# A change to a kernel

A Trainium2 kernel in raw Bass. Each change is traced through the code before it is run; then its result is given, and at the end why.

## The inputs

From the reference program:

~~~python
D_MODEL = 1024
BATCH = 1
SEQ = 512
DEPTH = 1
PLE_DIM = 256
D_MIX = D_MODEL
W_GRP = D_MIX // 4
N_HEADS_GRP = 4
HEAD_DIM = W_GRP // N_HEADS_GRP
GMLP_CHUNK = 128
RGLRU_CONV = 4
RGLRU_C = 8.0
HGRN_CHUNK = 64
POOL_WINDOWS = (2, 4, 8, 16)
D_FF = 2816
FFN_CONV = 3
EPS = 1e-6
COLS_A = 2 * W_GRP
COLS_B = 2 * W_GRP
COLS_C = 4 * W_GRP
COLS_D = W_GRP
OFF_B = COLS_A
OFF_C = OFF_B + COLS_B
OFF_D = OFF_C + COLS_C
D_PROJ = OFF_D + COLS_D
DEPTH_2 = 2
HEAD_DIM_2 = 64
ATTN_Q_HEADS = 8
ATTN_KV_HEADS = 2
ATTN_GROUP = ATTN_Q_HEADS // ATTN_KV_HEADS
ATTN_WIDTH = ATTN_Q_HEADS * HEAD_DIM_2
ATTN_KV_WIDTH = ATTN_KV_HEADS * HEAD_DIM_2
WINDOW = 128
ATTN_BLOCK = 128
RWKV_HEADS = 8
RWKV_WIDTH = RWKV_HEADS * HEAD_DIM_2
DECAY_LORA = 64
ICLR_LORA = 64
GATE_LORA = 128
RWKV_SIZES = (RWKV_WIDTH, RWKV_WIDTH, RWKV_WIDTH, DECAY_LORA, ICLR_LORA, GATE_LORA)
RWKV_COLS = sum(RWKV_SIZES)
RWKV_LN_EPS = 64e-5
RET_HEADS = 8
RET_WIDTH = RET_HEADS * HEAD_DIM_2
RET_CHUNK = 128
def setup_inputs(seed=0):
    out = dict(first_inputs(seed))
    for name, value in second_inputs(seed + 1).items():
        if name != "x":
            out[name + "_2"] = value
    return out
def setup_inputs(seed=0):
    import zlib
    import numpy as np
    out = dict(_drawn_inputs(seed))
    spreads = {}
    factors = {'a_ln_g': 8.0,
     'a_ln_b': 7.787,
     'b_ba': 8.0,
     'b_bx': 8.0,
     'c_norm_g': 5.286,
     'norm2_g': 2.71,
     'norm3_g': 26.327,
     'attn_q_norm_g_2': 8.0,
     'attn_k_norm_g_2': 8.0,
     'attn_sinks_2': 147.906,
     'rwkv_w2_2': 8.0,
     'rwkv_a0_2': 3.614,
     'rwkv_k_k_2': 7.183,
     'rwkv_k_a_2': 5.912,
     'rwkv_lnx_g_2': 6.065,
     'rwkv_lnx_b_2': 5.984,
     'norm2_g_2': 2.706}
    for name, (base, spread) in spreads.items():
        noise = np.random.default_rng([zlib.crc32(name.encode()), seed]).standard_normal(out[name].shape)
        drawn = base * np.exp(spread * noise) if base else spread * noise
        out[name] = jnp.asarray(drawn.astype(out[name].dtype))
    for name, factor in factors.items():
        out[name] = (out[name] * factor).astype(out[name].dtype)
    return out
~~~

## The kernel

This version passes the check below. Parts that the changes do not touch are left out, as marked.

~~~python
from contextlib import ExitStack
import numpy as np
import concourse.bass as bass
from concourse import mybir
F32, F32R, U32 = mybir.dt.float32, mybir.dt.float32r, mybir.dt.uint32
ACT, ALU = mybir.ActivationFunctionType, mybir.AluOpType
AX = mybir.AxisListType
P = 128
T = 512
NT = T // P
D = 1024
DC = D // P
# ... lines 13 to 20 left out
B1_IN, X_OUT, O_PAIRS, PE_PAIRS = 9, 4, 24, 8
FFN_PAIRS = sum(PARTS) + X_OUT * len(PARTS)
B1_PAIRS = B1_IN + 2 * X_OUT + FFN_PAIRS + PE_PAIRS
# ... lines 24 to 58 left out
    lev = [(i[:, None] // (2 * m) == i[None, :] // (2 * m)) & (i[:, None] % (2 * m) < m) & (i[None, :] % (2 * m) >= m)
           for m in (1, 2, 4, 8, 16, 32, 64)]
# ... lines 61 to 80 left out
def build(nc, dram, out):
    ctx = ExitStack()
    with ctx:
# ... lines 84 to 132 left out
        z_at, _ = place("z_at", (6, T), offset=rw_at + 2 * C4)
# ... lines 134 to 170 left out
        an = {}
        for name, shape in (("v", (2, P)), ("s", (2, 4, 2 * P)), ("pT", (8, 2, P)), ("o", (4, P)), ("mx", (8,)),
                            ("nm", (8,)), ("sum", (8,)), ("es", (8,))):
            an[name], _ = place("an_" + name, shape)
        at[0] = max(end_rt, at[0])
        an["k"], _ = place("an_k", (2, P + T))
        assert at[0] <= 229376, at[0]
        at[0] = mixer
        an["rs"], _ = place("an_rs", (4, T))
        an["sq"], _ = place("an_sq", (5, T))
        assert at[0] <= end_rt, at[0]
        acc = [ctx.enter_context(nc.psum_tensor(f"acc{s}", [P, T], F32)) for s in range(2)]
        bank = [ctx.enter_context(nc.psum_tensor(f"bank{s}", [P, T], F32)) for s in range(6)]
# ... lines 184 to 194 left out
        y_ready, x_in, squared = sem("y_ready"), [sem(f"x_in{c}") for c in range(DC)], sem("squared")
# ... lines 196 to 203 left out
        s2 = {n: sem("rw_" + n) for n in (
            "z", "lora_in", "wa", "sig", "kks", "L", "exp", "nrm_in", "nrm", "rn", "root", "kh", "ops", "tr", "tok",
            "sc", "scev", "g1", "tl", "y", "yi", "g", "xt", "gev", "w", "wev", "au", "auev", "tq", "tev", "qev", "dd", "y0", "st",
            "yo", "gd", "ysq", "yvar", "yroot", "gate", "done")}
        s3 = {n: sem("rt_" + n) for n in (
            "z", "sw", "vT", "rot", "sc", "st", "ktr", "kz", "vt", "o", "rev", "osb", "osum", "root", "silu", "done")}
        s4 = {n: sem("an_" + n) for n in (
            "sq", "ss", "root", "kn", "kc", "sc", "mx", "p", "pn", "pT", "pTe", "o", "done")}
# ... lines 212 to 225 left out
        def _(sp):
# ... lines 227 to 246 left out
            load(B1_IN - 2, ("w1_in", "w1_in"), I + 2, from_pair=2); I += B1_IN
# ... lines 248 to 253 left out
            load(PE_PAIRS, ("w1_pg", "w1_pe"), I); I += PE_PAIRS
            with sp.Fori(0, LAYERS) as l:
# ... lines 256 to 261 left out
                sp.wait_ge(s2["done"], l * NT + NT)
# ... lines 263 to 275 left out
        def _(pool):
# ... lines 277 to 301 left out
            split(B1_IN, (DC, DC), 0)
# ... lines 303 to 309 left out
            split_pair((4, 4), B1_IN)
# ... lines 311 to 317 left out
            split_pair((4, 4), B1_IN + 1)
# ... lines 319 to 333 left out
            split_pair((4, 4), B1_IN + 2)
# ... lines 335 to 352 left out
            split_pair((4, 4), B1_IN + 3)
            split(X_OUT, (4, 4), B1_IN + X_OUT)
            I = ffn_split(B1_IN + 2 * X_OUT)
            split(PE_PAIRS, (DC, 2), I)
# ... lines 357 to 390 left out
        def _(pe):
# ... lines 392 to 396 left out
            def slot(s, I, a, chunks, early=False):
                hi, lo = a
                if early:
                    pe.wait_ge(w_half[s], I + 1)
                else:
                    pe.wait_ge(w_split[s], I + 2)
                pe.wait_ge(acc_free[s], I + 1)
                pe.sem_inc(pe_turn, 1)
                n = len(chunks)
                for m, v in ((0, hi), (0, lo), (1, hi)):
                    w = (w_hi, w_lo)[m]
                    if early and m == 1:
                        pe.wait_ge(w_split[s], I + 2)
                        pe.sem_inc(pe_turn, 1)
                    for k, c in enumerate(chunks):
                        last = mm(acc[s][:], w[:, s, k * P:(k + 1) * P], v[:, c, :], v is hi and m == 0 and k == 0, m == 1 and k == n - 1)
                    if v is lo:
                        last.then_inc(hi_done[s], 1)
                last.then_inc(slot_done[s], 1)
# ... lines 416 to 429 left out
            def normed(pairs, I, count, stat):
                late(0, I, xg, full, xg_ready, count)
                stats(stat)
                slot(1, I, xg, full)
# ... lines 434 to 439 left out
            def hid_slots(I, n, count, ahead=0):
                if not ahead:
                    late(0, I, hid, range(n), hid_ready, count)
                    slot(1, I, hid, range(n))
# ... lines 444 to 462 left out
            def slots(pairs, I0, a, chunks):
                with pe.Fori(0, pairs) as i:
                    for s in range(2):
                        slot(s, I0 + i, a, chunks)
            xg, hid, yy, em = (xg_hi, xg_lo), (hid_hi, hid_lo), (y_hi, y_lo), (emb_hi, emb_lo)
            y1, y2, four = (y1_hi, y1_lo), (y2_hi, y2_lo), range(4)
# ... lines 469 to 487 left out
            slot(1, 0, xg, full)
            def pair(i):
                for s in range(2):
                    slot(s, i, xg, full)
# ... lines 492 to 521 left out
            pair(7)
            itok = z[:, 16:18, :].rearrange("p (s t) c -> p s (t c)", s=1)[:, 0, :].rearrange("p (n c) -> p n c", n=NT)
            count = 0
            for lev in range(8):
                pe.wait_ge(s1["qk"], lev + 1)
                for half in range(2):
                    if count >= 12:
                        pe.wait_ge(s1["sca"], count - 11)
                    elif count >= 2:
                        pe.wait_ge(s1["scev"], count - 1)
                    elif count == 0:
                        pe.wait_ge(s1["gel"], 1)
                    for tile in range(2):
                        for j in range(2):
                            for p in range(2):
                                sl = slice((2 * half + tile) * P, (2 * half + tile + 1) * P)
                                r = slice(p * HD, (p + 1) * HD)
                                kk, qq = (m1[("tc", "th")[lev % 2]], m1[("tb", "tg")[lev % 2]]) if lev < 7 else (m1["te"], z[:, 6:8, :])
                                last = mm(bank[2 * (count % 2) + p][:, (2 * tile + j) * P:(2 * tile + j + 1) * P],
                                          kk[r, j, sl], qq[r, j, sl], True, True)
                    last.then_inc(s1["sc"], 1)
                    count += 1
                if lev == 0:
                    pe.wait_ge(s1["z"], 7)
# ... lines 546 to 556 stand in the diff
                    for n in range(NT - 1):
                        for j in range(2):
# ... lines 559 to 564 stand in the diff
                        for j in range(2):
                            last = mm(bank[4 + n // 2][:, (2 * (n % 2) + j) * P:(2 * (n % 2) + j + 1) * P], states(n)[:, j * P:(j + 1) * P],
                                      itok[:, n, j * P:(j + 1) * P], True, True)
                    last.then_inc(s1["kv"], 1)
            pe.wait_ge(s1["st"], NT - 1)
            pe.wait_ge(s1["qe"], 1)
            for j in range(2):
                for n in range(1, NT):
                    sl = slice(n * P, (n + 1) * P)
                    mm(bank[4 + j][:, sl], states(n - 1)[:, j * P:(j + 1) * P], z[:, 14 + j, sl], n == 1, False, True)
            pe.wait_ge(s1["scev"], 12)
            pe.wait_ge(s1["sca"], 4)
            for j in range(2):
                for n in range(NT):
                    for p in range(2):
                        h = 2 * j + p
                        last = mm(bank[4 + j][p * HD:(p + 1) * HD, n * P:(n + 1) * P], itok[:, n, h * HD:(h + 1) * HD],
                                  att[:, n // 2, p, 2 * (n % 2) + j, :], False, True, True)
                last.then_inc(s1["os"], 1)
            pe.wait_ge(s1["pool"], 1)
            for j in range(2):
                last = mm(bank[2 + j][:], K["dw"][:, j, :], z[:, 12 + j, :], True, True)
            last.then_inc(s1["dwy"], 1)
            for j in range(2):
# ... lines 589 to 591 left out
            late(0, B1_IN + X_OUT, yy, rest, y_ready, 4, (2, 3, 0, 1))
            slot(1, B1_IN + X_OUT, yy, rest)
            slots(X_OUT - 1, B1_IN + X_OUT + 1, yy, rest)
            I = feed_forward(B1_IN + 2 * X_OUT, 0, DC, 2, 10)
            late(0, I, xg, full, xg_ready, 2 * DC)
            stats(3)
            slot(1, I, em, range(2))
            with pe.Fori(1, PE_PAIRS) as i:
                slot(0, I + i, xg, full, early=True)
                slot(1, I + i, em, range(2), early=True)
            stats(4)
            with pe.Fori(0, LAYERS) as l:
                I = B1_PAIRS + l * LAYER_PAIRS
                def after(name, j, k, per):
                    pe.wait_ge(s2[name], l * 4 * per + j * per + k)
                    pe.sem_inc(pe_turn, 1)
# ... lines 608 to 776 left out
                slot(1, I, xg, full)
                with pe.Fori(1, 3) as i:
                    for s in range(2):
                        slot(s, I + i, xg, full)
# ... lines 781 to 785 left out
                with pe.Fori(3, 6) as i:
                    for s in range(2):
                        slot(s, I + i, xg, full)
                for k in range(3, -1, -1):
                    sums(0, k)
                with pe.Fori(6, RW_PAIRS) as i:
                    for s in range(2):
                        slot(s, I + i, xg, full)
# ... lines 794 to 797 left out
                def query_sums(i):
                    pe.wait_ge(s4["sq"], AT_PAIRS * l + i + 1)
                    pe.sem_inc(pe_turn, 1)
                    for c in range(2 * i, 2 * i + 2):
                        last = head_sums(bank[c][:], an["sq"][:, c, :])
                    last.then_inc(s4["ss"], 1)
                def key_sums():
                    pe.wait_ge(s4["sq"], AT_PAIRS * l + AT_PAIRS)
                    pe.sem_inc(pe_turn, 1)
                    head_sums(bank[4][:], an["sq"][:, 4, :])
                    for n in range(NT):
                        last = nc.tensor.transpose(bank[5][:, n * P:(n + 1) * P], z_at[:, 5, n * P:(n + 1) * P], K["ident"][:])
                    last.then_inc(s4["ss"], 1)
                slot(0, I, xg, full)
                slot(1, I, xg, full)
                variance(3)
                slot(0, I + 1, xg, full)
                slot(1, I + 1, xg, full)
                query_sums(0)
                slot(0, I + 2, xg, full)
                after("done", 3, 1, 1)
                query_sums(1)
                slot(1, I + 2, xg, full)
                I = I + AT_PAIRS
                pe.wait_ge(s4["root"], AT_PAIRS * l + 1)
                pe.sem_inc(pe_turn, 1)
                pe.wait_ge(s2["done"], l * NT + NT)
# ... lines 825 to 828 left out
                def after(sems, name, n, k=1, per=1):
                    pe.wait_ge(sems[name], (l * NT + n) * per + k)
                    pe.sem_inc(pe_turn, 1)
# ... lines 832 to 835 left out
                def values(n):
                    if n == 0:
                        pe.wait_ge(s4["root"], AT_PAIRS * l + AT_PAIRS)
# ... lines 839 to 842 left out
                def attend(n):
                    after(s4, "kc", n)
                    for j in range(4):
                        for p in range(2):
                            r = slice(p * HD, (p + 1) * HD)
                            last = mm(bank[2 * p + j // 2][:, (j % 2) * 2 * P:(j % 2 + 1) * 2 * P], z_at[r, j, n * P:(n + 1) * P],
                                      an["k"][r, j // 2, n * P:(n + 2) * P], True, True)
                    last.then_inc(s4["sc"], 1)
                rotate(0)
                for n in range(NT):
# ... lines 853 to 858 left out
                    else:
                        slot(0, F, xg, full)
# ... lines 861 to 870 left out
                    slot(1, F, y1, four)
# ... lines 872 to 884 left out
                    slot(0, F + 1, xg, full)
                    after(s3, "osb", n)
                    head_sums(bank[4][:], rt["sq"][:].rearrange("p a b -> p (a b)")).then_inc(s3["osum"], 1)
                    if n < NT - 1:
                        rotate(n + 1)
                        values(n + 1)
                    else:
                        after(s3, "rev", NT)
                        attend(0)
                    slot(1, F + 1, y1, four)
                I = O + 2 * NT
                for n in range(NT):
                    F = I + 2 * n
                    slot(0, F, xg, full)
                    if n == 0:
                        pe.wait_ge(s3["done"], l * NT + NT)
                        pe.sem_inc(pe_turn, 1)
                    slot(1, F, y2, four)
                    slot(0, F + 1, xg, full)
                    for p in range(2):
                        after(s4, "pn", n, p + 1, 2)
                        for j in range(4):
                            for b in range(2):
                                last = nc.tensor.transpose(bank[2 * p + j // 2][:, (2 * (j % 2) + b) * P:(2 * (j % 2) + b + 1) * P],
                                                           an["s"][:, p, j, b * P:(b + 1) * P], K["ident"][:])
                        last.then_inc(s4["pT"], 1)
                    slot(1, F + 1, y2, four)
                    after(s4, "pTe", n)
                    if n < NT - 1:
                        attend(n + 1)
                    for h in range(8):
                        j, p = h // 2, h % 2
                        kv = h // 4
                        for b in range(2):
                            last = mm(bank[4][p * HD:(p + 1) * HD, j * P:(j + 1) * P], an["v"][:, b, kv * HD:(kv + 1) * HD],
                                      an["pT"][:, 4 * p + j, b, :], b == 0, b == 1)
                    last.then_inc(s4["o"], 1)
                I = I + 2 * NT
                slot(0, I, xg, full)
                pe.wait_ge(s4["done"], l * NT + NT)
                pe.sem_inc(pe_turn, 1)
                slot(1, I, y1, four)
                with pe.Fori(1, DC) as j:
                    slot(0, I + j, xg, full)
                    slot(1, I + j, y1, four)
                I = I + DC
                hid0 = FFC + l * (DC + FFC)
                hid_slots(I, DC, hid0); I = I + X_OUT
                feed_forward(I, hid0 + DC, DC * (2 * l + 4), 2 * l + 6)
        @block.vector
        def _(dve):
            v = nc.vector
            for s in range(2):
                dve.sem_inc(acc_free[s], 1)
            def tt(o, a, b, op=ALU.mult):
                return v.tensor_tensor(o, a, b, op)
            def done(s, I):
# ... lines 942 to 953 left out
            def add_to_x(I0, rounds=None, final=False):
                def low_half(j):
                    dve.wait_ge(hi_ready, rounds + j + 1)
                    tt(sumsq[:], sumsq[:], bank[2 + j % 2][:], ALU.add)
                    tt(xg_lo[:, j, :], bank[j % 2][:], bits(xg_hi[:, j, :]), ALU.subtract).then_inc(xg_ready, 1)
                if rounds is not None:
                    v.memset(sumsq[:], 0.0)
                for j in range(DC):
                    done(j % 2, I0 + j // 2)
# ... lines 963 to 966 left out
                    if rounds is not None:
                        dve.sem_inc(x_ready, 1)
                        if j > 0:
                            low_half(j - 1)
                if rounds is not None:
                    dve.drain()
                    low_half(DC - 1)
            def scaled(s, I, dst):
                done(s, I)
# ... lines 976 to 1129 left out
            def decays(lev):
                m, e = 1 << lev, m1[("ta", "tf")[lev % 2]]
                for j in range(2):
                    lj = lf[:, j, :].rearrange("p (b m) -> p b m", m=2 * m)
                    tt(e[:, j, :].rearrange("p (b m) -> p b m", m=2 * m), lj, lj[:, :, m - 1:m].to_broadcast([P, T // (2 * m), 2 * m]), ALU.subtract)
                dve.drain()
                dve.sem_inc(s1["ex"], 1)
# ... lines 1137 to 1144 left out
            def chosen(lev):
                for half in range(2):
                    dve.wait_ge(s1["sc"], 2 * lev + half + 1)
                    for p in range(2):
                        v.copy_predicated(att[:, half, p], mid(K["hgmask"][:, lev, :], 4), r3(bank[2 * half + p][:], 4))
                    dve.drain()
                    dve.sem_inc(s1["scev"], 1)
            def added(tiles):
                if 0 in tiles:
                    dve.wait_ge(s1["kv"], 1)
                    ms(z[:, 8:10, :])
                    dve.drain()
                for n in tiles:
                    for j in range(2):
                        for p in range(2):
                            r, c = slice(p * HD, (p + 1) * HD), slice(j * P + p * HD, j * P + (p + 1) * HD)
                            new = bank[4 + n // 2][r, (n % 2) * 2 * P + c.start:(n % 2) * 2 * P + c.stop]
                            if n == 0:
                                v.tensor_copy(states(n)[r, c], new)
                            else:
                                v.scalar_tensor_tensor(states(n)[r, c], states(n - 1)[r, c], sml[r, 56 + 4 * j + n:57 + 4 * j + n], new,
                                                       ALU.mult, ALU.add)
                    dve.drain()
                    dve.sem_inc(s1["st"], 1)
            def partial(i):
                for s in range(2):
                    done(s, B1_IN + i)
                    tt(x[:, 2 * i + s, :], x[:, 2 * i + s, :], acc[s][:], ALU.add).then_inc(acc_free[s], 1)
            decays(0)
# ... lines 1174 to 1198 stand in the diff
                    added(range(1, NT - 1))
            dve.sem_inc(s1["qk"], 1)
            partial(3)
            dve.wait_ge(s1["sca"], 4)
            chosen(7)
            for j in range(2):
                dve.wait_ge(s1["os"], j + 1)
                v.tensor_copy(m1["tb"][:, j, :], bank[4 + j][:])
                dve.drain()
                tt(m1["ta"][:, j, :], m1["tb"][:, j, :], m1["tb"][:, j, :])
                dve.drain()
                dve.sem_inc(s1["osq"], 1)
            dve.wait_ge(s1["dwy"], 1)
            for j in range(2):
                v.tensor_scalar(m1["tg"][:, j, :], bank[2 + j][:], col(U_DS + j), None, ALU.mult)
            dve.drain()
            for j in range(2):
                splitted(y_hi[:, 6 + j, :], y_lo[:, 6 + j, :], m1["tg"][:, j, :]).then_inc(y_ready, 1)
            dve.wait_ge(s1["o"], 1)
            tt(m1["tb"][:], m1["tb"][:], m1["ta"][:])
            dve.drain()
            for j in range(2):
                v.scalar_tensor_tensor(m1["tb"][:, j, :], m1["tb"][:, j, :], col(U_CN + j), z[:, 10 + j, :], ALU.mult, ALU.mult)
            dve.drain()
            for j in range(2):
                splitted(y_hi[:, 4 + j, :], y_lo[:, 4 + j, :], m1["tb"][:, j, :]).then_inc(y_ready, 1)
            dve.drain()
            ms(ffn["pad"][:, :, 0:2])
            add_to_x(B1_IN + X_OUT, DC)
            norm_end(2)
            I, pre = B1_IN + 2 * X_OUT, 0
# ... lines 1230 to 1258 left out
            ms(sumsq[:])
            ms(sumsq_fin)
            dve.drain()
            def embedding_gate(j):
                scaled(0, I + j, ffn["t"][:]).then_inc(acc_free[0], 1)
                dve.drain()
                dve.sem_inc(h_pre, 1)
            def embedding(j):
                dve.wait_ge(h_act, FFC + j + 1)
                done(1, I + j)
                tt(bank[1][:], acc[1][:], ffn["act"][:]).then_inc(acc_free[1], 1)
                dve.drain()
                tt(x[:, j, :], x[:, j, :], bank[1][:], ALU.add)
                dve.drain()
                dve.sem_inc(x_ready, 1)
            def squares(j, count):
                dve.wait_ge(hi_ready, 3 * DC + count)
                tt(sumsq[:], sumsq[:], bank[2 + j % 2][:], ALU.add)
                tt(sumsq_fin, sumsq_fin, bank[4 - 4 * (j % 2)][:], ALU.add)
            def low_half(c, count):
                dve.wait_ge(hi_ready, 3 * DC + count)
                v.scalar_tensor_tensor(xg_lo[:, c, :], x[:, c, :], K["gains"][:, G_L, c:c + 1], bits(xg_hi[:, c, :]),
                                       ALU.mult, ALU.subtract).then_inc(xg_ready, 1)
            for j in range(PE_PAIRS):
# ... lines 1283 to 1292 stand in the diff
            for c in range(2, DC):
                low_half(c, DC + 1 + c)
            dve.wait_ge(root_ready, 4)
            v.tensor_copy(rstd_fin, rstd[:])
            tt(sumsq[:], sumsq_fin, rstd[:])
            dve.drain()
            tt(sumsq[:], sumsq[:], rstd[:])
            dve.drain()
            dve.sem_inc(sumsq_ready, 1)
            vec2 = K["vec2"]
            def pcol(k, n=4):
                return vec2[:, k:k + n]
            with dve.Fori(0, LAYERS) as l:
                I = B1_PAIRS + l * LAYER_PAIRS
                dve.wait_ge(layer_in, load_wait * (1 + len(RWKV)) * (l + 1))
                dve.wait_ge(root_ready, 2 * l + 5)
                tt(rstd[:], rstd[:], rstd_fin)
                dve.drain()
                v.tensor_scalar(rw["stay"][:], pcol(V_MU, 14), -1.0, 1.0, ALU.mult, ALU.add)
                v.scalar_tensor_tensor(rw["centre"][:], K["headones"][:], -1.0 / HD, K["ident"][:], ALU.mult, ALU.add)
                def shifted(i, s, j):
                    h, zj = bank[2 + s], z_rw[:, j, :]
                    scaled(s, I + i, h[:]).then_inc(acc_free[s], 1)
                    dve.drain()
# ... lines 1317 to 1320 left out
                def after(name, j, k, per):
                    dve.wait_ge(s2[name], l * 4 * per + j * per + k)
# ... lines 1323 to 1329 left out
                def decays(j, step):
                    zr, zk = z_rw[:, j, :], z_rw[:, 4 + j, :]
                    if step == 1:
                        after("sig", j, 1, 1)
                        dve.sem_inc(dve_turn, 1)
                        v.tensor_tensor_scan(Lr, K["reset64"][:], eM, 0.0, ALU.mult, ALU.add)
                        dve.drain()
                    elif step == 2:
                        tt(eM, Lr, eM, ALU.subtract)
                        v.tensor_scalar(rw["end"][:], in_chunks(Lr)[:, :, CH - 1], -DECAY, None, ALU.mult)
                        say("L")
                    elif step == 4:
                        after("sig", j, 1, 1)
                        dve.sem_inc(dve_turn, 1)
                        v.tensor_scalar(kp, ra, -1.0, pcol(V_KA + j, 1), ALU.add, ALU.mult)
                        dve.drain()
                    elif step == 5:
                        v.scalar_tensor_tensor(kp, kp, 1.0, zk, ALU.add, ALU.mult)
                        dve.drain()
                    elif step == 6:
                        v.scalar_tensor_tensor(bon, zr, pcol(V_RK + j, 1), kp, ALU.mult, ALU.mult)
                        say("nrm_in")
# ... lines 1352 to 1365 left out
                def low(j):
                    tt(y1_lo[:, j, :], z_rw[:, 4 + j, :], bits(y1_hi[:, j, :]), ALU.subtract)
                    say("done")
# ... lines 1369 to 1373 left out
                def rwkv_pair(j):
# ... lines 1375 to 1418 left out
                    for lev in range(1, 6):
# ... lines 1420 to 1430 left out
                        elif lev == 5:
                            take(0, 1)
                            if j < 3:
                                decays(j + 1, 1)
# ... lines 1435 to 1444 left out
                        elif lev == 4 and j < 3:
                            decays(j + 1, 4)
# ... lines 1447 to 1449 left out
                    if j < 3:
                        for step in (2, 5, 6):
                            decays(j + 1, step)
                    after("dd", j, 1, 7)
                    v.tensor_copy(rw["S"][:, 1, :], bank[2][:, 0:HD])
# ... lines 1455 to 1464 left out
                        v.scalar_tensor_tensor(rw["S"][:, i + 1, :], rw["S"][:, i, :], rw["pc"][:, n, c:c + 1],
                                               bank[2 + c][:, n * HD:(n + 1) * HD], ALU.mult, ALU.add)
# ... lines 1467 to 1473 left out
                for i in range(RW_PAIRS):
# ... lines 1475 to 1480 left out
                    if i == 3:
                        for step in range(1, 3):
                            decays(0, step)
                    if i == 4:
                        for step in range(4, 7):
                            decays(0, step)
# ... lines 1487 to 1490 left out
                ms(an["k"][:, :, 0:P])
                def normalise_queries(i):
                    dve.wait_ge(s4["root"], AT_PAIRS * l + i + 1)
                    for c in (2 * i, 2 * i + 1):
                        v.scalar_tensor_tensor(z_at[:, c, :], z_at[:, c, :], pcol(V_GQ, 1), an["rs"][:, c, :], ALU.mult, ALU.mult)
                for i in range(AT_PAIRS):
                    for s in range(2):
                        scaled(s, I + i, z_at[:, 2 * i + s, :]).then_inc(acc_free[s], 1)
# ... lines 1499 to 1503 left out
                    for c in (2 * i, 2 * i + 1):
                        if c < 5:
                            tt(an["sq"][:, c, :], z_at[:, c, :], z_at[:, c, :])
                    dve.drain()
                    dve.sem_inc(s4["sq"], 1)
# ... lines 1509 to 1515 left out
                def branch(i, first, dst):
                    dve.wait_ge(o_sig, l * O_PAIRS + i + 1)
                    done(1, first + i)
# ... lines 1519 to 1525 left out
                def after(sems, name, n, k=1, per=1):
                    dve.wait_ge(sems[name], (l * NT + n) * per + k)
# ... lines 1528 to 1546 left out
                for n in range(NT):
# ... lines 1548 to 1553 left out
                    dve.wait_ge(s4["root"], AT_PAIRS * l + AT_PAIRS)
                    for kv in (1, 0):
                        r, at_n = slice(kv * HD, (kv + 1) * HD), slice(n * P + P, n * P + 2 * P)
                        v.scalar_tensor_tensor(an["k"][r, kv, at_n], z_at[r, 4, n * P:(n + 1) * P], vec2[r, V_GK:V_GK + 1],
                                               an["k"][r, 0, at_n], ALU.mult, ALU.mult)
                    dve.drain()
                    dve.sem_inc(s4["kn"], 1)
# ... lines 1561 to 1582 left out
                    say(s3, "done")
                ms(an["v"][:])
                dve.drain()
                def attended(n):
                    after(s4, "o", n)
                    v.tensor_copy(an["o"][:], r3(bank[4][:], 4))
                    dve.drain()
                    splitted(tile_of(y1_hi, 0, 4, n), tile_of(y1_lo, 0, 4, n), an["o"][:])
                    say(s4, "done")
                for n in range(NT):
                    def add_branch(k):
                        j = 2 * n + k
                        branch(DC + j, O, ffn["sq"][:])
                        tt(mixed[:, j, :], mixed[:, j, :], ffn["sq"][:], ALU.add)
                        dve.drain()
                    mask = K["atmask"][:, n, :]
                    after(s4, "sc", n)
                    for p in range(2):
                        hs = slice(4 * p, 4 * p + 4)
                        for b in range(2):
                            v.scalar_tensor_tensor(an["s"][:, p, 2 * b:2 * b + 2, :], r3(bank[2 * p + b][:], 2), HD ** -0.5, mid(mask, 2),
                                                   ALU.mult, ALU.add)
                        dve.drain()
                        v.tensor_reduce(an["mx"][:, hs], an["s"][:, p], AX.X, ALU.max)
                        dve.drain()
                        tt(an["mx"][:, hs], an["mx"][:, hs], pcol(V_SINK + 4 * p, 4), ALU.max)
                        dve.drain()
                        v.tensor_scalar(an["nm"][:, hs], an["mx"][:, hs], -1.0, None, ALU.mult)
                        tt(an["es"][:, hs], pcol(V_SINK + 4 * p, 4), an["mx"][:, hs], ALU.subtract)
                        say(s4, "mx")
                        if n == 0 and p == 0:
# ... lines 1614 to 1623 stand in the diff
                        tt(an["sum"][:, hs], an["sum"][:, hs], an["es"][:, hs], ALU.add)
                        dve.drain()
                        v.reciprocal(an["sum"][:, hs], an["sum"][:, hs])
# ... lines 1627 to 1635 stand in the diff
                with dve.Fori(0, DC) as j:
                    gate(2 * DC + j, O)
                    branch(2 * DC + j, O, ffn["h"][:])
                    tt(ffn["h"][:], ffn["h"][:], mixed[:, j, :], ALU.add)
                    dve.drain()
                    splitted(hid_hi[:, j, :], hid_lo[:, j, :], ffn["h"][:]).then_inc(hid_ready, 1)
                I = I + O_PAIRS
                dve.drain()
                add_to_x(I, 5 * DC + 2 * DC * l); I = I + X_OUT
                norm_end(2 * l + 6)
                swiglu(I, FFC + PE_PAIRS + l * FFC, 6 * DC + 2 * DC * l)
                ms(rstd_fin, 1.0)
                dve.drain()
                dve.sem_inc(sumsq_ready, 1)
        @block.scalar
        def _(act):
            def fn(o, i, f, **kw):
                return nc.scalar.activation(o, i, f, **kw)
            def rsqrt(o, sums, n, eps=None):
                if eps is None:
                    fn(o, sums, ACT.Ln)
                else:
                    fn(o, sums, ACT.Ln, scale=1.0 / n, bias=K["eps"][:, eps:eps + 1])
                act.drain()
                return fn(o, o, ACT.Exp, scale=-0.5)
            LOG_EXP, EXP_TANH, SIGMOID, SILU, GELU, SQRT = (
                "natural_log_exp_and_others", "exp_and_others", "sigmoid_and_others", "silu_and_others",
                "gelu_apprx_tanh_and_others", "sqrt_and_others")
            def table(name):
                nc.scalar.preload_act_table_set(name)
            def roots(count, load=True):
                if load:
                    table(LOG_EXP)
                act.wait_ge(stat_ready, count)
                act.sem_inc(act_turn, 1)
                rsqrt(rstd[:], bank[5][:], D, 0).then_inc(root_ready, 1)
            def high_halves(added, gain):
                table(LOG_EXP)
# ... lines 1674 to 1680 left out
            def gates(n, pre0, f, name, src="t"):
                table(name)
# ... lines 1683 to 1686 left out
            table(LOG_EXP)
# ... lines 1688 to 1701 left out
            table(GELU)
            act.wait_ge(s1["z"], 2)
            fn(z[:, 4:6, :], z[:, 4:6, :], ACT.Gelu_apprx_tanh).then_inc(s1["act1"], 1)
            table(SIGMOID)
# ... lines 1706 to 1711 left out
            table(GELU)
# ... lines 1713 to 1718 left out
            table(EXP_TANH)
# ... lines 1720 to 1722 left out
            table(LOG_EXP)
# ... lines 1724 to 1731 left out
            table(SQRT)
            act.wait_ge(s1["hx"], 1)
            fn(m1["tb"][:], m1["tb"][:], ACT.Sqrt, scale=2.0).then_inc(s1["hl"], 1)
            table(SIGMOID)
            act.wait_ge(s1["lf"], 1)
            fn(m1["te"][:], z[:, 8:10, :], ACT.Sigmoid, scale=-1.0)
            table(LOG_EXP)
# ... lines 1739 to 1741 left out
            table(SILU)
            act.wait_ge(s1["z"], 6)
            fn(z[:, 6:8, :], z[:, 6:8, :], ACT.Silu)
            table(LOG_EXP)
            for lev in range(7):
# ... lines 1747 to 1751 left out
                if lev == 0:
                    act.wait_ge(s1["vT"], 2)
                    for b in range(2):
                        last = fn(z[:, 16 + b, :], bank[4 + b][:], ACT.Copy)
# ... lines 1756 to 1763 left out
                if lev == KH_LEV + 1:
                    act.wait_ge(s1["khT"], 1)
                    for n in range(NT - 1):
                        last = fn(states(n), bank[4 + n // 2][:, (n % 2) * 2 * P:(n % 2 + 1) * 2 * P], ACT.Copy)
                    last.then_inc(s1["khv"], 1)
            for lev in (5, 6):
# ... lines 1770 to 1772 left out
                for half in range(2):
                    act.wait_ge(s1["sc"], 2 * lev + half + 1)
                    for p in range(2):
                        for r in range(0, P, 2 * m):
                            last = fn(att[r:r + m, half, p, :, r + m:r + 2 * m], r3(bank[2 * half + p][r:r + m, :], 4)[:, :, r + m:r + 2 * m], ACT.Copy)
                    last.then_inc(s1["sca"], 1)
            table(SILU)
            act.wait_ge(s1["z"], 8)
            fn(z[:, 10:12, :], z[:, 10:12, :], ACT.Silu)
            table(LOG_EXP)
            for j in range(2):
                act.wait_ge(s1["on"], j + 1)
                fn(m1["ta"][:, j, :], bank[j][:], ACT.Ln, scale=1.0 / HD, bias=K["eps"][:, 0:1])
            act.drain()
            fn(m1["ta"][:], m1["ta"][:], ACT.Exp, scale=-0.5).then_inc(s1["o"], 1)
            high_halves(0, G_N2)
            roots(2, False)
            gates(FFC, 0, ACT.Gelu_apprx_tanh, GELU, "cv")
            high_halves(DC, G_N3)
            roots(3, False)
            table(SIGMOID)
            def finished(j):
                act.wait_ge(x_ready, 2 * DC + j + 1)
                fn(bank[2 + j % 2][:], x[:, j, :], ACT.Square)
                fn(bank[4 - 4 * (j % 2)][:], x[:, j, :], ACT.Square, scale=K["gains"][:, G_FIN, j:j + 1])
                fn(x[:, j, :], x[:, j, :], ACT.Identity, scale=K["gains"][:, G_FIN, j:j + 1]).then_inc(hi_ready, 1)
            def high_half(c):
                fn(xg_hi[:, c, :], x[:, c, :], ACT.Identity, scale=K["gains"][:, G_L, c:c + 1]).then_inc(hi_ready, 1)
            for j in range(PE_PAIRS):
                act.wait_ge(h_pre, FFC + j + 1)
# ... lines 1803 to 1809 stand in the diff
                high_half(c)
            finished(DC - 1)
            for c in range(2, DC - 1):
# ... lines 1813 to 1819 stand in the diff
                act.wait_ge(s2["z"], 2 * l + 1)
                act.sem_inc(act_turn, 1)
                fn(z_rw[0:HD, 12, :], z_rw[0:HD, 12, :], ACT.Tanh)
                fn(z_rw[:, 13, :], z_rw[:, 13, :], ACT.Sigmoid).then_inc(s2["lora_in"], 1)
                vec2 = K["vec2"]
                def after(name, j, k, per):
                    act.wait_ge(s2[name], l * 4 * per + j * per + k)
                    act.sem_inc(act_turn, 1)
                def vcol(k):
                    return vec2[:, k:k + 1]
                def sigmoids(j):
                    after("wa", j, 1, 1)
                    fn(rw["eM"][:], bank[0][:], ACT.Sigmoid, bias=vcol(V_W0 + j))
                    fn(rw["a"][:], bank[5][:], ACT.Sigmoid, bias=vcol(V_A0 + j)).then_inc(s2["sig"], 1)
                def keys(j):
                    fn(rw["kk"][:], z_rw[:, 4 + j, :], ACT.Identity, scale=vcol(V_KK + j))
                    fn(rw["sq"][:], z_rw[:, 4 + j, :], ACT.Square, scale=vcol(V_KK + j)).then_inc(s2["kks"], 1)
                def exponentials(j):
                    after("L", j, 1, 1)
                    fn(rw["AR"][:, :, 0, :], r3(rw["eM"][:], NT), ACT.Exp, scale=-DECAY)
                    act.drain()
                    fn(rw["eM"][:], rw["Lr"][:], ACT.Exp, scale=DECAY)
                def to_end(j):
                    for i in range(8):
                        at = slice(i * CH, (i + 1) * CH)
                        fn(rw["Dl"][:, at], rw["Lr"][:, at], ACT.Exp, scale=DECAY, bias=rw["end"][:, i:i + 1])
                def swapped(p, src):
                    G = rw["G"][:, p].rearrange("p n t -> p (n t)")
                    if p == 0:
                        last = fn(G, src, ACT.Copy)
                    else:
                        for c in range(2):
                            last = fn(G[(1 - c) * HD:(2 - c) * HD, :], src[c * HD:(c + 1) * HD, :], ACT.Copy)
                    last.then_inc(s2["gev"], 1)
                def read_out(j):
                    after("yo", j, 1, 1)
                    y = z_rw[:, 4 + j, :].rearrange("p (n c t) -> p n c t", n=NT, c=2)
                    for c in range(2):
                        fn(y[:, :, c, :], r3(bank[4 + c][:, 0:T // 2], NT), ACT.Copy)
# ... lines 1859 to 1863 left out
                def rwkv_pair(j):
# ... lines 1865 to 1872 left out
                    fn(rw["tokV"][:].rearrange("p n e -> p (n e)"), bank[0][:], ACT.Copy)
                    fn(rw["tokK"][:].rearrange("p n e -> p (n e)"), bank[5][:], ACT.Copy).then_inc(s2["tok"], 1)
                    after("tr", j, 2, 2)
                    fn(rw["AW"][:, :, 0, 0, :], r3(bank[2][:], NT)[:, :, 0:HD], ACT.Copy)
                    for c in range(2):
                        fn(rw["AW"][(1 - c) * HD:(2 - c) * HD, :, 1, 0, :], r3(bank[2][c * HD:(c + 1) * HD, :], NT)[:, :, HD:P], ACT.Copy)
                    for p in range(2):
                        last = fn(rw["SCB"][:, p, :, 2, :], r3(bank[1][:], NT)[:, :, p * HD:(p + 1) * HD], ACT.Copy)
# ... lines 1881 to 1883 left out
                    if j < 3:
                        table(SIGMOID)
                    for lev in range(1, 6):
# ... lines 1887 to 1894 left out
                        if lev == 2:
                            after("w", j, 1, 1)
                            for p in range(2):
                                last = fn(rw["AW"][:, :, p, 1, :], r3(bank[(5, 0)[p]][:, 0:T // 2], NT), ACT.Copy)
                            last.then_inc(s2["wev"], 1)
                        elif lev == 3 and j < 3:
                            table(LOG_EXP)
                    after("au", j, 1, 1)
                    fn(rw["AU"][:, 0].rearrange("p n s t -> p (n s t)"), bank[0][:], ACT.Copy).then_inc(s2["auev"], 1)
                    after("tq", j, 1, 1)
                    for c in range(2):
                        last = fn(rw["T"][:, :, c, :], r3(bank[c][:], NT)[:, :, HD:P], ACT.Copy)
# ... lines 1907 to 1915 left out
                table(LOG_EXP)
# ... lines 1917 to 1926 left out
                def root_of(count, pairs):
                    act.wait_ge(s4["ss"], AT_PAIRS * l + count)
# ... lines 1929 to 1935 left out
                for i in range(2):
                    root_of(i + 1, [(an["rs"][:, c, :], c) for c in (2 * i, 2 * i + 1)]).then_inc(s4["root"], 1)
                root_of(3, [(an["k"][:, 0, P:], 4)])
                fn(z_at[:, 5, :], bank[5][:], ACT.Copy).then_inc(s4["root"], 1)
                table(SILU)
                act.wait_ge(s3["z"], l + 1)
                act.sem_inc(act_turn, 1)
                def after(sems, name, n, k=1, per=1):
                    act.wait_ge(sems[name], (l * NT + n) * per + k)
                    act.sem_inc(act_turn, 1)
                for n in range(NT):
                    after(s3, "vT", n)
                    fn(rt["vt"][:], bank[5][:], ACT.Copy).then_inc(s3["vt"], 1)
                    if n > 0:
                        after(s3, "done", n - 1)
                    fn(rt["gs"][:], tile_of(z_rt, 8, 4, n), ACT.Silu).then_inc(s3["silu"], 1)
                    table(SIGMOID)
                    gate_sigmoid(2 * n)
                    table(LOG_EXP)
                    after(s3, "osum", n)
                    rsqrt(rt["sq"][:], r3(bank[4][:], 4), HD, 0).then_inc(s3["root"], 1)
                    table(SIGMOID)
                    after(s4, "kn", n)
                    for kv in range(2):
                        r, q, at_n = slice(kv * HD, (kv + 1) * HD), slice((1 - kv) * HD, (2 - kv) * HD), slice(n * P + P, n * P + 2 * P)
                        last = fn(an["k"][q, kv, at_n], an["k"][r, kv, at_n], ACT.Copy)
                    last.then_inc(s4["kc"], 1)
                    gate_sigmoid(2 * n + 1)
                    table(SILU)
                table(EXP_TANH)
                act.drain()
                for n in range(NT):
                    for p in range(2):
                        after(s4, "mx", n, p + 1, 2)
                        fn(an["es"][:, 4 * p:4 * p + 4], an["es"][:, 4 * p:4 * p + 4], ACT.Exp)
                        for h in range(4 * p, 4 * p + 4):
                            s1h = an["s"][:, p, h % 4, :]
# ... lines 1973 to 1978 stand in the diff
                        after(s4, "pT", n, p + 1, 2)
                        for b in (2 * p, 2 * p + 1):
                            last = fn(an["pT"][:, 2 * b:2 * b + 2].rearrange("p a b c -> p (a b c)"), bank[b][:], ACT.Copy)
                    last.then_inc(s4["pTe"], 1)
                    gate_sigmoid(DC + 2 * n + 1)
                    table(EXP_TANH)
                table(SIGMOID)
                with act.Fori(0, DC) as i:
                    gate_sigmoid(2 * DC + i)
                high_halves(3 * DC + 2 * DC * l, G_L + 1 + 2 * l)
                roots(2 * l + 6, False)
                gates(FFC, FFC + PE_PAIRS + l * FFC, ACT.Silu, SILU)
                high_halves(4 * DC + 2 * DC * l, G_L + 2 + 2 * l)
def slots(w, order=None):
    k, n = w.shape[0] // P, w.shape[1] // P
    s = w.reshape(k, P, n, P).transpose(2, 1, 0, 3)
    if order is not None:
        s = s[np.asarray(order)]
    return np.ascontiguousarray(s).reshape(-1, 2, P, k * P)
def columns(v):
    return np.ascontiguousarray(v.reshape(-1, P).T)
def per_head(v):
    return np.concatenate([v, v]).reshape(P, 1)
# ... lines 2002 to 2020 left out
    both = [c for j in range(FFC) for c in (j, FFC + j)]
# ... lines 2022 to 2084 left out
~~~

## The check

Each version is built for the chip and then run in the instruction-level simulator with its race detector on. The run must end, and the outputs must be finite and agree with the reference within bounds. A version can fail by a data race, a semaphore race, a deadlock, NaN or inf, wrong values, a read of memory that it has not written, or a refusal by the build. The simulator fills memory that was never written with NaN and refuses most reads of bytes that still belong to an earlier tile.

## Change 1, to the kernel above

~~~diff
--- before.py
+++ after.py
@@ -546,11 +546,6 @@
                     pe.wait_ge(s1["sig"], 1)
                     transposed(4, m1["th"])
                     pair(8)
-                if 2 <= lev < 6:
-                    if lev == 2:
-                        pe.wait_ge(y_ready, 4)
-                    for s in range(2):
-                        slot(s, B1_IN + lev - 2, yy, four)
                 if lev == KH_LEV:
                     pe.wait_ge(s1["kh"], 1)
                     pe.wait_ge(s1["iev"], 1)
@@ -559,6 +554,11 @@
                             o = bank[4 + n // 2][:, (2 * (n % 2) + j) * P:(2 * (n % 2) + j + 1) * P]
                             last = nc.tensor.transpose(o, z[:, 8 + j, n * P:(n + 1) * P], K["ident"][:])
                     last.then_inc(s1["khT"], 1)
+                if 2 <= lev < 6:
+                    if lev == 2:
+                        pe.wait_ge(y_ready, 4)
+                    for s in range(2):
+                        slot(s, B1_IN + lev - 2, yy, four)
                 if lev == KV_LEV:
                     pe.wait_ge(s1["khv"], 1)
                     for n in range(NT - 1):
@@ -1174,25 +1174,24 @@
             take(6, m1["th"])
             decays(1)
             for lev in range(7):
-                if 0 < lev < 6:
-                    decays(lev + 1)
                 dve.wait_ge(s1["hl"], lev + 2)
                 if lev == 1:
                     dve.wait_ge(s1["vT"], 2)
                 decayed(lev)
                 dve.sem_inc(s1["qk"], 1)
-                if 0 < lev < 6:
-                    chosen(lev - 1)
-                if lev > 3:
-                    partial(lev - 4)
                 if lev == 0:
                     for j in range(2):
                         splitted(y_hi[:, j, :], y_lo[:, j, :], m1["tg"][:, j, :])
                     dve.drain()
                     dve.sem_inc(y_ready, 4)
                     take(7, z[:, 10:12, :])
-                if lev == 1:
+                if lev == 2:
                     take(8, z[:, 12:14, :])
+                if 0 < lev < 6:
+                    chosen(lev - 1)
+                    decays(lev + 1)
+                if 2 < lev < 6:
+                    partial(lev - 3)
                 if lev == KV_LEV + 1:
                     added(range(1))
                 if lev == KV_LEV + 2:
@@ -1283,10 +1282,9 @@
                 embedding_gate(j)
                 if j > 0:
                     squares(j - 1, j)
-                if j == PE_PAIRS - 1:
-                    low_half(0, DC)
                 embedding(j)
-            low_half(1, DC + 1)
+            for c in range(2):
+                low_half(c, DC + c)
             squares(DC - 1, DC + 2)
             dve.drain()
             dve.sem_inc(sumsq_ready, 1)
@@ -1614,10 +1612,6 @@
                             gate(DC, O)
                     if n > 0:
                         gate(DC + 2 * n, O)
-                        after(s4, "o", n - 1)
-                    v.tensor_copy(an["v"][:, 0, :], an["v"][:, 1, :])
-                    dve.drain()
-                    v.tensor_copy(an["v"][:, 1, :], z_at[:, 5, n * P:(n + 1) * P])
                     for p in range(2):
                         hs = slice(4 * p, 4 * p + 4)
                         after(s4, "p", n, p + 1, 2)
@@ -1627,9 +1621,9 @@
                         dve.drain()
                         tt(an["s"][:, p], an["s"][:, p], bc(an["sum"][:, hs], 2 * P))
                         say(s4, "pn")
+                    add_branch(0)
                     if n > 0:
                         attended(n - 1)
-                    add_branch(0)
                     gate(DC + 2 * n + 1, O)
                     add_branch(1)
                 attended(NT - 1)
@@ -1803,7 +1797,6 @@
                 fn(ffn["act"][:], ffn["t"][:], ACT.Sigmoid).then_inc(h_act, 1)
                 if j < PE_PAIRS - 1:
                     finished(j)
-            table(LOG_EXP)
             act.drain()
             act.wait_ge(slot_done[0], B1_PAIRS + 1)
             for c in range(2):
@@ -1813,7 +1806,7 @@
                 high_half(c)
             act.drain()
             high_half(DC - 1)
-            roots(4, False)
+            roots(4)
             with act.Fori(0, LAYERS) as l:
                 roots(2 * l + 5)
                 table(SIGMOID)
@@ -1973,6 +1966,12 @@
                             fn(s1h, s1h, ACT.Exp, bias=an["nm"][:, h:h + 1], accum_out=an["sum"][:, h:h + 1])
                         act.drain()
                         act.sem_inc(s4["p"], 1)
+                        if p == 0:
+                            if n > 0:
+                                after(s4, "o", n - 1)
+                            fn(an["v"][:, 0, :], an["v"][:, 1, :], ACT.Copy)
+                            act.drain()
+                            fn(an["v"][:, 1, :], z_at[:, 5, n * P:(n + 1) * P], ACT.Copy)
                     table(SIGMOID)
                     gate_sigmoid(DC + 2 * n)
                     for p in range(2):
~~~

### Trace

1. The diff, hunk by hunk.
- PE, level loop: the slots for pairs `B1_IN + lev - 2` (acc[0..1], `y_ready`) move after the KH_LEV transposes (bank[4], bank[5], `khT`).
- DVE, level loop: `decays(lev + 1)` moves after `chosen(lev - 1)`. `take(8)` moves from level 1 to level 2, before `chosen`. `partial` runs at levels 3, 4, 5 as `partial(lev - 3)`.
- DVE, embedding tail: `low_half(0, DC)` moves after the last `embedding`.
- DVE, attention: the two `an["v"]` copies and the wait on `s4["o"]` leave.
- DVE, attention: `add_branch(0)` now precedes `attended(n - 1)` (bank[4], `an["o"]`, y1, `s4["done"]`).
- ACT, embedding tail: `table(LOG_EXP)` goes, and `roots(4, False)` becomes `roots(4)`.
- ACT, attention: the two `an["v"]` copies and the `o` wait arrive after p = 0's exponentials.

2. PE hunk. Can the earlier transposes overwrite bank[4] or bank[5] too soon? They keep `pe.wait_ge(s1["kh"], 1)` and `pe.wait_ge(s1["iev"], 1)`, and the slots write only acc. The bank owner is therefore unchanged. The producer of `kh` is left out. `khT` comes earlier, so ACT's `act.wait_ge(s1["khT"], 1)` is met no later on account of the slots.

3. DVE level order. Level 0 waits hl >= 2, met by `decays(0)` and `decays(1)`. Level 1 waits hl >= 3 and raises qk to 2; `chosen(0)` waits sc 1 and 2, then `decays(2)` writes `ta`. The earlier user of `ta` was `decayed(0)`. At level 2 the wait is hl >= 4, which needs `decays(2)`, already issued. At level 5 `decays(6)` is issued and level 6 waits hl >= 8. Could `chosen` before `decays` form a cycle? `chosen(1)` needs sc 3 and 4. PE's count 2 waits scev >= 1 and count 3 waits scev >= 2, both given by `chosen(0)`. No cycle appears in those lines.

4. `take(8)` at level 2. PE's first y slot waits acc_free >= B1_IN + 1 = 10, which needs take 8's release. At level 2 PE first does scores with count 4 (scev >= 3) and count 5 (scev >= 4), then the slots. DVE raises qk to 3, takes pair 8, whose slots PE issued at level 0, then gives scev 3 and 4 in `chosen(1)`. The waits are met in that order.

5. `partial`. At level 3 DVE runs `partial(0)` on pair B1_IN, issued by PE at level 2. PE got there with qk = 3 and scev 4, both given before. At level 4 `partial(1)` needs PE's level 3 slots, and acc_free for them comes from `partial(0)`. At level 5 `partial(2)` needs level 4, where qk 5 is out. `partial(3)` follows the loop and needs PE level 5 with qk 6. Pool's order of `split_pair` against its mixer work is left out, so a cycle through Pool cannot be ruled out here, nor is one shown.

6. Embedding tail on DVE. `hi_ready` over 3·DC runs: finished(0..6) gives 7, high_half(0) 8, high_half(1) 9, finished(7) 10. `low_half(0, DC)` waits 8, `low_half(1, DC + 1)` waits 9, `squares(DC - 1, DC + 2)` waits 10. ACT's two high halves do not need `low_half`, and finished(7) needs only `x_ready` from `embedding(7)`. The counts close.

7. ACT tables. Between the Sigmoids and `roots(4)` only Identity and Square run; `finished` already ran both under SIGMOID. The Trainium skill's ScalarE page says cheap functions such as copy and identity sit in every set. `roots(4)` loads LOG_EXP before its Ln. This closes.

8. `an["v"]` on ACT: is the first read initialised? DVE's `ms(an["v"][:])` and `dve.drain()` precede its `say(s4, "mx")`, and ACT waits `after(s4, "mx", n, p + 1, 2)` before the copy. `z_at[:, 5, :]` is ACT's own Copy, with the `act.drain()` before the n loop between. Inside an iteration a drain separates the read of block 1 from its overwrite. The operands are ordinary SBUF, legal for ScalarE.

9. Does PE read v(n) after those copies? PE waits `after(s4, "pTe", n)`, attached to a later ACT instruction; the Trainium skill calls the ScalarE queue strict FIFO, and ACT's drain is also followed by p = 1's drain before `p` is raised again, which leads through `pn` and `pT` to `pTe`. The overwrite at n = 1 waits o >= 1. PE raises that after pTe(0) and attend(1), neither of which needs ACT's n = 1 work, so no cycle.

10. `attended(n - 1)` moved. It reads bank[4] through `v.tensor_copy(an["o"][:], r3(bank[4][:], 4))`. PE writes bank[4] again in the output matmuls of iteration n. What holds PE back? Trip n = 1, with F = I + 2, has these PE waits:
- slot(0,F), slot(1,F): acc_free from iteration 0.
- slot(0,F+1): acc_free[0] >= F + 2, released by `gate(DC + 2)`, before `pn`.
- the transposes: `pn` (1, both p), before `add_branch(0)`.
- slot(1,F+1): acc_free[1] >= F + 2, which needs slot(1,F) evacuated, that is `branch` inside `add_branch(0)` of n = 1.
- pTe(1): ACT, after `pT`; its `gate_sigmoid(DC + 2)` follows the gate already named.
- attend(2): `kc` from the earlier phase.
Then bank[4] is written.

11. In the old order `attended(0)` stood before `add_branch(0)`, so acc_free[1] carried its read of bank[4] to PE. Now `branch` consumes acc[1] first and `attended(0)` follows. Its body is partly left out, but `done(1, first + i)` and the accumulator release belong to it. The next DVE release after `attended(0)` is `gate(DC + 3)` for acc[0], which PE needs only at slot(0,F) of n = 2, after the bank[4] matmuls.

12. Is there another path? PE waits `s4["done"]` only after the n loop, at l·NT + NT. ACT's new wait is on `o` n - 1, raised by PE, so it says nothing of DVE's read. ACT's `gate_sigmoid(DC + 2n + 1)` follows `pTe`. The w_split and w_half waits come from Pool, whose lines are partly left out; nothing printed ties them to DVE's attended. So attended(0)'s read of bank[4] and o(1)'s write have no order. The same holds at n = 2 and at n = 3 (attended(1), attended(2)). attended(3) has no later o in the layer.

13. PE and DVE would touch the same bank and all quadrants. The Trainium skill's PSUM page says such an overlap raises a collision and that software must guard it by semaphore. In time DVE probably reads during slot(1,F+1)'s matmuls, so the values may well come out right; the lack of an edge remains on every schedule.

14. Ranking. The early hunks close on the printed waits, apart from Pool's unseen order. The `an["v"]` move closes through `mx`, `o` and `pTe`. The swap of `add_branch(0)` and `attended(n - 1)` takes away the only printed edge protecting bank[4], from n = 1 on. The forecast is a data race between PE's output matmuls and DVE's bank[4] copy.

Verdict before the run: it fails with a data race (chance of passing: 10 in 100).

### Result

The version failed with a data race.

~~~text
PsumBankConflict: PSUM bank conflict (core 0): PE WRITE(bank4) and the earlier DVE READ(bank4) both use PSUM bank 6, partitions 0-31, and nothing orders them: the earlier instruction is DVE instruction #1036 and engine PE is only synchronized with DVE instructions through #1034.
Prior Instruction I-11240 : DVE TensorCopy wait:S[an_o]>=R[DVE_tmp_9863] out=[dt.float32@an_o_163_set:[[512, 128], [1, 512]]] in=[dt.float32@bank4_set:[[512, 128], [1, 512]]] 
Current Instruction I-7404 :  PE Matmult out=[dt.float32@bank4_set:[[512, 64], [1, 128]]] in=[dt.float32@an_pT_162_set:[[2048, 128], [1, 128]], dt.float32@an_v_160_set:[[256, 128], [1, 64]]] start_tensor_calc=True stop_tensor_calc=False tile_size=(128, 64) tile_position=(0, 0) 
~~~

## Trying a fix

Step 12 found this fault. The message's prior instruction, the DVE TensorCopy waiting on `an_o`, is the `attended(n - 1)` copy; its current Matmult, PE's output matmul, overwrites `bank4`, PSUM bank 6. PE must wait for that `s4["done"]`, which keeps the swap.

~~~diff
--- before.py
+++ after.py
@@ -913,4 +913,6 @@
                     if n < NT - 1:
                         attend(n + 1)
+                    if n > 0:
+                        after(s4, "done", n - 1)
                     for h in range(8):
                         j, p = h // 2, h % 2
~~~

For n = 1, 2 and 3 the wait asks for l·NT + n, the count that `attended(n - 1)` raises after reading bank[4]. DVE gets there on `o` of n - 1, slot(1, F) and ACT's gate after `pT`, all issued before PE's wait, so no cycle should form. Each later `done` needs an `o` that follows the wait. The left-out use of `pe_turn` and faults later in the layer are the remaining risk, and a small one. Chance of passing: 88 in 100.

The patched version passed the check.

The pass confirms that the wait closes the race and leaves no cycle in the simulator; the patched version was not run on a chip. It is a cure and keeps the swap. It gives up any overlap of PE's output matmuls with `attended(n - 1)`, whose `splitted` it also awaits. Putting `attended(n - 1)` back before `add_branch(0)` should also order the two, through the acc[1] release, but it undoes the swap and was not run. "ACT's gate after `pT`" is false: `gate_sigmoid(DC + 2 * n)` precedes that wait.

## Why change 1 failed

The rule is the one in step 13: guard a bank and quadrant by semaphore, since two engines there at once raise PSUM_COLLISION, and a colliding read mostly returns wrong data. A late copy would also read new sums. A chip is thus exposed whenever timing lets them meet; whether it does is not run.

Before the change, `attended(n - 1)` preceded the branch, so the acc[1] release also covered the copy.

The trace in hindsight. The forecast was right, and by the right cause. Steps 10 to 12 decided it.

One small slip: step 3 says level 0's hl >= 2 is "met by `decays(0)` and `decays(1)`". The printed Sqrt activation already adds one to `hl`, so only one more is needed; the lines that would add it are left out.

Steps 5 and 12 rested on left-out Pool lines, and step 11 on the unseen body of `branch`. The message settles step 12 and agrees with step 11, though it does not show that body. The patched version's pass settles step 5's doubt about a cycle for the simulator. Step 13's "probably reads during slot(1,F+1)'s matmuls" is a guess, not run.

To carry over. When an access to a buffer moves past a semaphore release on its own engine, check whether that release was the only thing holding back another engine's conflicting access, which in PSUM is any access to the same bank and quadrant, even though the release is named for another buffer.
